# A change to a kernel

A Trainium2 kernel in Tile. Each change is traced through the code before it is run; then its result is given, and at the end why.

## The inputs

From the reference program:

~~~python
D_MODEL = 2048
BATCH = 1
SEQ = 256
DEPTH = 1
LRU_WIDTH = D_MODEL
LRU_HEADS = 16
LRU_HEAD_DIM = LRU_WIDTH // LRU_HEADS
CONV_W = 4
LRU_C = 8.0
HEAD_DIM = 128
N_Q_HEADS = 16
N_KV_HEADS = 4
GQA_GROUP = N_Q_HEADS // N_KV_HEADS
WINDOW = 128
ATTN_WIDTH = N_Q_HEADS * HEAD_DIM
KV_WIDTH = N_KV_HEADS * HEAD_DIM
N_BRANCHES = 2
C_IN = 2 * LRU_WIDTH + ATTN_WIDTH + 2 * KV_WIDTH + N_BRANCHES * D_MODEL
SPLITS = tuple(np.cumsum([LRU_WIDTH, LRU_WIDTH, ATTN_WIDTH, KV_WIDTH, KV_WIDTH]).tolist())
FFN_HIDDEN = int(math.ceil(8 * D_MODEL / 3 / 256) * 256)
N_MOD = 6
EPS = 1e-6
kernel_name = "hybrid_rglru_swa_sink_adaln_block"
_drawn_inputs = setup_inputs
def setup_inputs(seed: int = 0) -> dict:
    key = jax.random.key(seed)
    ks = jax.random.split(key, 24)
    f32 = jnp.float32
    def nrm(k, shape, scale):
        return jax.random.normal(k, shape, f32) * scale
    a0 = jax.random.uniform(ks[11], (DEPTH, LRU_WIDTH), f32, 0.9, 0.999)
    p0 = a0 ** (1.0 / LRU_C)
    lru_lambda = jnp.log(p0) - jnp.log1p(-p0)
    return {
        "x": nrm(ks[0], (BATCH, SEQ, D_MODEL), 1.0),
        "c": nrm(ks[1], (BATCH, D_MODEL), 1.0),
        "ada_w": nrm(ks[2], (DEPTH, D_MODEL, N_MOD * D_MODEL), D_MODEL ** -0.5),
        "ada_b": nrm(ks[3], (DEPTH, N_MOD * D_MODEL), 0.01),
        "norm1_g": 1.0 + nrm(ks[4], (DEPTH, D_MODEL), 0.02),
        "w_in": nrm(ks[5], (DEPTH, D_MODEL, C_IN), D_MODEL ** -0.5),
        "b_in": nrm(ks[6], (DEPTH, C_IN), 0.01),
        "conv_w": nrm(ks[7], (DEPTH, CONV_W, LRU_WIDTH), CONV_W ** -0.5),
        "conv_b": nrm(ks[8], (DEPTH, LRU_WIDTH), 0.01),
        "lru_wa": nrm(ks[9], (DEPTH, LRU_HEADS, LRU_HEAD_DIM, LRU_HEAD_DIM), LRU_HEAD_DIM ** -0.5),
        "lru_ba": nrm(ks[10], (DEPTH, LRU_WIDTH), 0.01),
        "lru_wx": nrm(ks[12], (DEPTH, LRU_HEADS, LRU_HEAD_DIM, LRU_HEAD_DIM), LRU_HEAD_DIM ** -0.5),
        "lru_bx": nrm(ks[13], (DEPTH, LRU_WIDTH), 0.01),
        "lru_lambda": lru_lambda,
        "sinks": nrm(ks[14], (DEPTH, N_Q_HEADS), 0.5),
        "w_lru_out": nrm(ks[15], (DEPTH, LRU_WIDTH, D_MODEL), LRU_WIDTH ** -0.5),
        "w_attn_out": nrm(ks[16], (DEPTH, ATTN_WIDTH, D_MODEL), ATTN_WIDTH ** -0.5),
        "w_o": nrm(ks[17], (DEPTH, D_MODEL, D_MODEL), D_MODEL ** -0.5),
        "norm2_g": 1.0 + nrm(ks[18], (DEPTH, D_MODEL), 0.02),
        "w_ffn_in": nrm(ks[19], (DEPTH, D_MODEL, 2 * FFN_HIDDEN), D_MODEL ** -0.5),
        "w_ffn_out": nrm(ks[20], (DEPTH, FFN_HIDDEN, D_MODEL), FFN_HIDDEN ** -0.5),
        "final_g": 1.0 + nrm(ks[21], (D_MODEL,), 0.02),
    }
def setup_inputs(seed=0):
    import zlib
    import numpy as np
    out = dict(_drawn_inputs(seed))
    spreads = {}
    factors = {'ada_b': 2.782,
     'norm1_g': 4.259,
     'b_in': 4.816,
     'conv_b': 5.821,
     'lru_ba': 40.35,
     'lru_bx': 27.97,
     'sinks': 7.97,
     'norm2_g': 4.583,
     'final_g': 7.701}
    for name, (base, spread) in spreads.items():
        noise = np.random.default_rng([zlib.crc32(name.encode()), seed]).standard_normal(out[name].shape)
        drawn = base * np.exp(spread * noise) if base else spread * noise
        out[name] = __import__('jax').numpy.asarray(drawn.astype(out[name].dtype))
    for name, factor in factors.items():
        out[name] = (out[name] * factor).astype(out[name].dtype)
    return out
~~~

## The kernel

This version passes the check below. Parts that the changes do not touch are left out, as marked.

~~~python
import math
from contextlib import ExitStack
import concourse.bass as bass
import concourse.tile as tile
from concourse import mybir
from concourse.masks import make_identity
from concourse._compat import with_exitstack
F32 = mybir.dt.float32
F32R = mybir.dt.float32r
AF = mybir.ActivationFunctionType
ALU = mybir.AluOpType
AX = mybir.AxisListType
PSUM = bass.MemoryType.PSUM
P = 128
D = 2048
S = 256
NK = D // P
HID = 5632
NH = HID // P
EPS = 1e-6
NEG = -1.0e30
QK = 128 ** -0.5
CH = 1024
V_C, V_N1, V_N2 = 0, 16, 32
V_BIN = 48
V_CW = V_BIN + 88
V_CB = V_CW + 64
V_BA, V_BX, V_LAM = V_CB + 16, V_CB + 32, V_CB + 48
V_ADA = V_CB + 64
V_SINK = V_ADA + 96
NV = V_SINK + 16
SL_U, SL_LG, SL_Q, SL_K, SL_V, SL_GL, SL_GA = 0, 4, 8, 12, 13, 14, 18
ADA_T = (0, 1, 2, 3, 4)
AHEAD, N_HI, N_LO, N_ADA, N_B4 = 6, 4, 3, 2, 25
N_K = 1
N_WARM = (6, 15, 5)
N_PIECES, N_F, K_FIRST = 3, 4, 2
H_0 = 2.0
H_US = 0.07
AHEAD_T = 2.5
SLACK = (2.0, 2.0)
LATE = 1.0
T_START = (31.0, 33.0)
N_SPARE = 5
T_PE, T_DVE, T_ACT, T_DMA = 2.62 / 1024, 1.13 / 1024, 0.95 / 1024, 1.46 / 1024
@with_exitstack
def hybrid_layer(
    ctx: ExitStack, tc, vecs, x_t, ada_k, ada_t, ada_g, w_in, bv_row, bm_row, bg_row, lru_w, w_lru, w_att, w_o,
    w_f1, w_f2a, w_f2b, w_f2c, fg_row, out,
):
    nc = tc.nc
    ctx.enter_context(tc.manual_schedule())
    const = ctx.enter_context(tc.tile_pool(name="const", bufs=1))
    wp = ctx.enter_context(tc.tile_pool(name="wp", bufs=1))
    hp = ctx.enter_context(tc.tile_pool(name="hp", bufs=1))
    bp = ctx.enter_context(tc.tile_pool(name="bp", bufs=N_B4))
    ap_ = ctx.enter_context(tc.tile_pool(name="ap", bufs=1))
    sp = ctx.enter_context(tc.tile_pool(name="sp", bufs=2))
    ps_w = ctx.enter_context(tc.tile_pool(name="ps_w", bufs=4, space=PSUM))
    ps_m = ctx.enter_context(tc.tile_pool(name="ps_m", bufs=4, space=PSUM))
    dp = ctx.enter_context(tc.tile_pool(name="dp", bufs=1, space=bass.MemoryType.DRAM))
    used = {"b4": 0, "m": 0}
    room = {"b4": N_B4 - 1, "m": 4}
    def free(b4=0, m=0):
        used["b4"] -= b4
        used["m"] -= m
    def b4(name, dt=F32, shape=(4, S)):
        used["b4"] += 1
        return bp.tile([P, *shape], dt, tag="b4", name=name)
    def wtile(name):
        return ps_w.tile([P, 2, S], F32, tag="w", name=name)
    def mtile(name):
        used["m"] += 1
        return ps_m.tile([P, 512], F32, tag="m", name=name)
    def f32(ap):
        return ap.bitcast(F32)
    def rows(t):
        return slice(t * P, (t + 1) * P)
    def early_root():
        nc.scalar.activation(sp.tile([P, 1], F32, tag="st", name="early"), eps_t, AF.Sqrt)
    vec = const.tile([P, NV], F32, name="vec")
    nc.sync.dma_start(vec, vecs)
    def load_x(name):
        ts = []
        for q in range(4):
            t = b4(f"{name}{q}")
            nc.sync.dma_start(t, x_t[:, 4 * q:4 * q + 4, :])
            ts.append(t)
        return ts
    xT = load_x("xT")
    first = [b4(f"ak{i}", F32, (NK // 2, P)) for i in range(2)]
    for i in range(2):
        nc.sync.dma_start(first[i], ada_k[i])
    ones = const.tile([P, P], F32, name="ones")
    nc.vector.memset(ones, 1.0)
    eps_t = const.tile([P, 1], F32, name="eps_t")
    nc.vector.memset(eps_t, EPS)
    ident = const.tile([P, P], F32, name="ident")
    make_identity(nc, ident)
    def keep_warm(n):
        warm = mtile("warm")
        for _ in range(n):
            nc.tensor.matmul(warm[:, 0:P], lhsT=ones, rhs=ones, start=True, stop=True)
        free(m=1)
    keep_warm(N_WARM[0])
    cact = const.tile([P, NK], F32, name="cact")
    nc.scalar.activation(cact, vec[:, V_C:V_C + NK], AF.Silu)
    early_root()
    crow = ap_.tile([P, D], F32, tag="pal", name="crow")
    c_ps = []
    for i in range(4):
        cs = slice(i * 512, (i + 1) * 512)
        nc.vector.tensor_tensor(
            crow[:, cs].rearrange("p (j n) -> p j n", n=P), ident.unsqueeze(1).broadcast_to([P, 4, P]),
            cact[:, 4 * i:4 * i + 4].unsqueeze(2).broadcast_to([P, 4, P]), op=ALU.mult,
        )
        c_ps.append(mtile(f"c_ps{i}"))
        nc.tensor.matmul(c_ps[i], lhsT=ones, rhs=crow[:, cs], start=True, stop=True)
    sqx = [b4(f"sqx{q}") for q in range(4)]
    def squares(q):
        for h in ((slice(0, 4),) if q < 3 else (slice(0, 2), slice(2, 4))):
            nc.scalar.activation(sqx[q][:, h, :], xT[q][:, h, :], AF.Square)
        a = sqx[q]
        for n in (2, 1):
            nc.vector.tensor_tensor(a[:, 0:n, :], a[:, 0:n, :], a[:, n:2 * n, :], op=ALU.add)
        if q in (1, 2):
            nc.vector.tensor_tensor(a[:, 0, :], a[:, 0, :], sqx[q - 1][:, 0, :], op=ALU.add)
    def c_rows(a, b):
        for i in range(a, b):
            nc.vector.tensor_copy(crow[:, i * 512:(i + 1) * 512], c_ps[i])
            free(m=1)
    keep_warm(N_WARM[1])
    c_rows(0, 1)
    squares(0)
# ... lines 135 to 138 left out
    squares(3)
    sc_ps = wtile("sc_ps")[:, 0, 0:P]
    def sum_first(a, b):
        for k in range(a, b):
            nc.tensor.matmul(
                sc_ps, lhsT=cact[:, k:k + 1].broadcast_to([P, P]), rhs=first[k // 8][:, k % 8, :],
                start=k == 0, stop=k == NK - 1,
            )
    clock = {"pe": 0.0, "dve": 0.0, "act": 0.0, "dma": 0.0, "slack": SLACK[0]}
    def charge(dve=0.0, act=0.0):
        clock["dve"] = max(clock["dve"], clock["pe"]) + dve
        clock["act"] = max(clock["act"], clock["pe"]) + act
    def load_time(cols):
        clock["dma"] = max(clock["dma"], clock["pe"]) + cols * T_DMA
        return clock["dma"] + 2
# ... lines 154 to 156 left out
    def run_posts():
        for g in list(posts):
            try:
                charge(*next(g))
            except StopIteration:
                posts.remove(g)
    class Side:
        def __init__(self, gen, most=1):
            self.gen, self.most = gen, most
            self.cost = next(gen)
        def fits(self):
            c = self.cost
            return all(n == 0 or used[k] + n <= room[k] for k, n in zip(("b4", "m"), c[2:4])) and (len(c) < 5 or c[4]())
        def advance(self, force=False):
            if self.cost is None or not (force or self.fits()):
                return False
            charge(*self.cost[:2])
            self.cost = next(self.gen, None)
            return True
        def finish_to(self, there):
            while not there():
                assert self.advance(True)
        def finish(self, meanwhile):
            while self.cost is not None:
                if not self.advance():
                    clock["pe"] += 1
                    meanwhile()
    def run_sides(end):
        for s in sides:
            for _ in range(s.most):
                if s.cost is None:
                    break
                if max(clock["dve"], clock["pe"]) + s.cost[0] > end + clock["slack"]:
                    if s.fits():
                        return
                    break
                if max(clock["act"], clock["pe"]) + s.cost[1] > end + clock["slack"] or not s.advance():
                    break
    items = []
    live = {}
    at = {"load": 0, "hi": 0, "lo": 0}
    def do_load(i):
        src, cols = items[i][0], items[i][1]
        raw = wp.tile([P, CH], F32, tag="raw", name=f"raw{i}", bufs=AHEAD - 1)
        nc.sync.dma_start(raw[:, :cols], src)
        live[i] = [raw, None, None, load_time(cols)]
    def do_hi(i):
        cols, keep = items[i][1], items[i][4]
        if keep:
            hi = b4(f"hi{i}", F32R, (CH,))
        else:
            hi = wp.tile([P, CH], F32R, tag="hi", name=f"hi{i}", bufs=N_HI)
        nc.scalar.copy(hi[:, :cols], live[i][0][:, :cols])
        clock["act"] = max(clock["act"], live[i][3])
        charge(0, cols * T_ACT)
        live[i][1], live[i][3] = hi, clock["act"]
    def do_lo(i):
        cols, keep = items[i][1], items[i][4]
        if keep:
            lo = b4(f"lo{i}", F32R, (CH,))
        else:
            lo = wp.tile([P, CH], F32R, tag="lo", name=f"lo{i}", bufs=N_LO)
        raw, hi = live[i][0], live[i][1]
        nc.vector.tensor_tensor(lo[:, :cols], raw[:, :cols], f32(hi[:, :cols]), op=ALU.subtract)
        clock["dve"] = max(clock["dve"], live[i][3])
        charge(cols * T_DVE, 0)
        live[i][2], live[i][3] = lo, clock["dve"]
        live[i][0] = None
    def upto(what, fn, n):
        while at[what] < min(n, len(items)):
            fn(at[what])
            at[what] += 1
    def step(i):
# ... lines 230 to 242 left out
        if post is not None:
            posts.append(post())
    def in_rows_of(bank):
        return bank.rearrange("p j n -> p (j n)")
    def mm3(ps, l, r, start, stop):
        (lh, ll), (rh, rl) = l, r
        nc.tensor.matmul(ps, lhsT=lh, rhs=rh, start=start, stop=False, skip_group_check=True)
        nc.tensor.matmul(ps, lhsT=lh, rhs=rl, start=False, stop=False, skip_group_check=True)
        nc.tensor.matmul(ps, lhsT=ll, rhs=rh, start=False, stop=stop, skip_group_check=True)
    def add_slab(slab, name, act, k0, k1, post, in_rows=False, before=None, late=0):
        banks = []
        def products(a, b):
            def go(hi, lo):
                if a == k0 + late and before is not None:
                    before()
                if a == k0:
                    banks.extend(wtile(f"{name}_{k0}_{i}") for i in range(2))
                parts = [(kt, f) for kt in range(a, b) for f in range(2 if in_rows else 4)]
                if b == k1:
                    parts.sort(key=lambda p: p[1])
                for kt, f in parts:
                    first, last = kt == k0, kt == k1 - 1
                    ah, al = act(kt)
                    c0 = (kt - a) * 512
                    if in_rows:
                        w = (hi[:, c0:c0 + 512], lo[:, c0:c0 + 512])
                        mm3(banks[f].rearrange("p j n -> p (j n)"), (ah[:, rows(f)], al[:, rows(f)]), w, first, last)
                    else:
                        cs = slice(c0 + f * P, c0 + (f + 1) * P)
                        mm3(banks[f // 2][:, f % 2, :], (hi[:, cs], lo[:, cs]), (ah, al), first and f % 2 == 0, last)
            return go
        for a in range(k0, k1, 2):
            b = min(a + 2, k1)
            items.append((
                slab[:, a * 512:b * 512], (b - a) * 512, products(a, b), (lambda: post(banks)) if b == k1 else None,
                False, 1,
            ))
    modc = const.tile([P, 6, NK], F32, name="modc")
    class Halves:
        def __init__(self, srcs):
            self.srcs, self.got, self.n, self.own = srcs, [], 0, 0
            self.spare, self.limit, self.ahead = lambda: False, len(srcs), AHEAD_T
        def fetch(self):
            while self.n < min(len(self.srcs), self.limit) and clock["dma"] < clock["pe"] + self.ahead:
                if self.own < N_ADA:
                    t = wp.tile([P, CH], F32, tag="araw", name=f"aw{self.n}", bufs=N_ADA)
# ... lines 289 to 298 left out
        def here(self):
            return bool(self.got) and self.got[0][2] < clock["pe"] + LATE
        def take(self):
            t, kind, _ = self.got.pop(0)
            if kind == "own":
                self.own -= 1
            else:
                free(b4=1)
            return t
    cols_done = set()
# ... lines 309 to 329 left out
    h_both = hp.tile([P, NK, 2, S], F32R, tag="h", name="h_both")
    h_hi, h_lo = h_both[:, :, 0, :], h_both[:, :, 1, :]
    def hact(kt):
        while kt not in h_done:
            if not hmod.advance() and not ada.advance():
                clock["pe"] += 1
                halves.fetch()
        return h_hi[:, kt, :], h_lo[:, kt, :]
    normed = set()
    h_done = set()
    def x_norm(kt, n):
        x = xT[kt // 4][:, kt % 4:kt % 4 + n, :]
        nc.vector.tensor_tensor(x, x, rx.unsqueeze(1).broadcast_to([P, n, S]), op=ALU.mult)
        normed.update(range(kt, kt + n))
    hx = {}
    def h_f32(kt):
        tj = hx[kt] = sp.tile([P, S], F32, tag="t2", name=f"hx{kt}")
        nc.scalar.activation(
            tj, xT[kt // 4][:, kt % 4, :], AF.Identity, bias=modc[:, 0, kt:kt + 1], scale=modc[:, 1, kt:kt + 1],
        )
    def h_low(kt):
        nc.vector.tensor_tensor(h_lo[:, kt, :], hx[kt], f32(h_hi[:, kt, :]), op=ALU.subtract)
        h_done.add(kt)
    def modulated():
        for kt in range(2):
# ... lines 355 to 363 left out
        for kt in range(2, NK):
# ... lines 365 to 373 left out
        free(b4=4)
        make_mask()
    START = [s + g for g in range(4) for s in (SL_U, SL_LG)] + [SL_K, SL_V] + list(range(SL_Q, SL_Q + 4))
    ready = set()
    acc, ga = {}, {}
    def start_post(i, s):
        def post(banks):
            if i == 0:
                acc[s] = b4(f"acc{s}")
            a = acc[s]
            if i > 0:
                for b in range(2):
                    a2 = a[:, 2 * b:2 * b + 2, :]
                    nc.vector.tensor_tensor(a2, banks[b], a2, op=ALU.add)
                yield 1.2, 0
            elif s == SL_V:
                for b in range(2):
                    nc.vector.tensor_tensor(
                        a[:, 2 * b:2 * b + 2, :], banks[b], bvb[0].rearrange("p (j n) -> p j n", n=S), op=ALU.add
                    )
                yield 1.2, 0
            else:
                for f in range(4):
                    v = V_BIN + 4 * s + f
                    nc.scalar.activation(a[:, f, :], banks[f // 2][:, f % 2, :], AF.Identity, bias=vec[:, v:v + 1])
                yield 0, 1.6
            if i == 0 and s == SL_V:
                free(b4=1)
            if i == N_PIECES - 1:
                ready.add(s)
        return post
    def piece_ready(i):
        def before():
            if i == N_PIECES - 1:
                sides[:0] = mix
                halves.spare = lambda: False
                clock["slack"] = SLACK[1]
        return before
    bvb = []
    def load_bias():
        bvb.append(b4("bvb", F32, (512,)))
        nc.sync.dma_start(bvb[0], bv_row.partition_broadcast(P))
    class First:
        def __init__(self, slabs):
            self.slabs, self.w, self.banks = slabs, {}, []
        def load(self, kt):
            for n, s in enumerate(self.slabs):
                if n % 2 == 0:
                    t = b4(f"wf{kt}{n}", F32, (2, 512))
                self.w[kt, n] = t[:, n % 2, :]
                nc.sync.dma_start(t[:, n % 2, :], w_in[s][:, kt * 512:(kt + 1) * 512])
# ... lines 425 to 437 left out
        def post(self, n):
            for _ in start_post(0, self.slabs[n])(self.banks[n]):
                pass
            if n > 1:
                free(m=2)
# ... lines 443 to 465 left out
    def ada_rows():
# ... lines 467 to 471 left out
        pa = ap_.tile([P, D], F32, tag="pal", name="pa")
        nc.gpsimd.memset(pa, 0.0)
        nc.sync.dma_start(pa[0:1, :], bg_row)
        for kt in range(NK):
# ... lines 476 to 491 left out
    nsp = const.tile([P, NK], F32, name="nsp")
    psp = const.tile([P, NK], F32, name="psp")
    def decay(_):
        lam = vec[:, V_LAM:V_LAM + NK]
        e_ = sp.tile([P, NK], F32, tag="sm", name="e_")
        z_ = sp.tile([P, NK], F32, tag="sm2", name="z_")
        w_ = sp.tile([P, NK], F32, tag="sm3", name="w_")
# ... lines 499 to 502 left out
        nc.scalar.activation(z_, z_, AF.Exp, scale=-1.0)
# ... lines 504 to 522 left out
    def lru(g):
# ... lines 524 to 541 left out
        waiting = []
        def sigmoids():
            for ps, dst, i, vb in waiting:
                for j in range(2):
                    h = 4 * g + 2 * i + j
                    nc.scalar.activation(dst[:, 2 * i + j, :], ps[:, j, :], AF.Sigmoid, bias=vec[:, vb + h:vb + h + 1])
            waiting.clear()
            free(m=2)
        for i in range(2):
# ... lines 551 to 553 left out
            for w, dst, vb in ((0, r, V_BA), (1, ig, V_BX)):
                ps = mtile(f"lr{g}{w}{i}").rearrange("p (j n) -> p j n", n=S)
                for j in range(2):
# ... lines 557 to 559 left out
                    )
                waiting.append((ps, dst, i, vb))
        free(b4=1)
        yield 0, 1.4
# ... lines 564 to 586 left out
        free(b4=5)
# ... lines 588 to 593 left out
        free(b4=1)
        y_hi[g], y_lo[g] = yh, yl
    masks = []
    def make_mask():
        mask = sp.tile([P, 256], F32, tag="rx", name="mask", bufs=1)
        masks.append(mask)
        nc.vector.memset(mask, 0.0)
        nc.gpsimd.affine_select(
            out=mask[:, 0:P], in_=mask[:, 0:P], compare_op=ALU.is_gt, fill=NEG, base=0,
            pattern=[[1, P]], channel_multiplier=-1,
        )
        nc.gpsimd.affine_select(
            out=mask[:, P:256], in_=mask[:, P:256], compare_op=ALU.is_ge, fill=NEG, base=0,
            pattern=[[-1, P]], channel_multiplier=1,
        )
    at_hi, at_lo = {}, {}
    def attention(g):
# ... lines 611 to 615 left out
        for blk in range(2):
# ... lines 617 to 639 left out
            mx = sp.tile([P, 4], F32, tag="mx", name=f"mx{g}{blk}")
            nm = sp.tile([P, 4], F32, tag="nm", name=f"nm{g}{blk}")
            den = sp.tile([P, 4], F32, tag="den", name=f"den{g}{blk}")
            es = sp.tile([P, 4], F32, tag="es", name=f"es{g}{blk}")
# ... lines 644 to 650 left out
            for j in range(4):
                nc.scalar.activation(sc[:, j, :], sc[:, j, :], AF.Exp, bias=nm[:, j:j + 1], accum_out=den[:, j:j + 1])
            yield 0.8 + 0.3 * blk, 0
            nc.vector.tensor_tensor(den, den, es, op=ALU.add)
            nc.vector.reciprocal(den, den)
            for j in range(4):
                nc.vector.tensor_scalar(sc[:, j, :], sc[:, j, :], den[:, j:j + 1], None, op0=ALU.mult)
            yield 0, 0, 0, blk + 1
            pts, pTs = [], []
            for kb in range(blk + 1):
                pt = mtile(f"pt{g}{blk}{kb}")
                for j in range(4):
                    nc.tensor.transpose(pt[:, j * P:(j + 1) * P], sc[:, j, kb * P:(kb + 1) * P], ident)
                pts.append(pt)
            yield 0, 0.55 * (blk + 1)
            for kb in range(blk + 1):
                pT = sp.tile([P, 512], F32, tag="t2", name=f"pT{g}{blk}{kb}")
                nc.scalar.copy(pT, pts[kb])
                pTs.append(pT)
            free(m=blk + 1)
            yield 0, 0, 0, 1
            po = mtile(f"o{g}{blk}")
            for kb in range(blk + 1):
                nc.tensor.matmul(po, lhsT=vt[:, kb, g * P:(g + 1) * P], rhs=pTs[kb], start=kb == 0, stop=kb == blk)
            pov = po.rearrange("p (j n) -> p j n", n=P)
            dst = slice(blk * P, (blk + 1) * P)
            yield 0, 0.55
            nc.scalar.copy(oh[:, :, dst], pov)
            yield 0.6, 0
            nc.vector.tensor_tensor(ol[:, :, dst], pov, f32(oh[:, :, dst]), op=ALU.subtract)
            free(m=1)
        free(b4=2)
        at_hi[g], at_lo[g] = oh, ol
    def mixers(todo):
        for f, g in todo:
            yield from f(g)
    gl, m_hi, m_lo = {}, {}, {}
    bias = {}
    def load_gate_bias(s):
        def before():
            bias[s] = sp.tile([P, 512], F32, tag="bm", name=f"bm{s}", bufs=1)
            nc.sync.dma_start(bias[s], bm_row[(s - SL_GL) * 512:(s - SL_GL + 1) * 512].partition_broadcast(P))
        return before
    def gate_post(s, i, to):
        def post(banks):
            dst, b = b4(f"gate{s}", F32, (2, 512)), bias.pop(s)
            for t in range(2):
                nc.vector.tensor_tensor(dst[:, t, :], in_rows_of(banks[t]), b, op=ALU.add)
            yield 1.4, 0
            nc.scalar.activation(dst, dst, AF.Sigmoid)
            to[i] = dst
            yield 0, 1.1
        return post
    def gated(banks, g):
        for t in range(2):
            nc.vector.tensor_tensor(g[:, t, :], in_rows_of(banks[t]), g[:, t, :], op=ALU.mult)
    def lru_post(s):
        def post(banks):
            if s == 3:
                free(b4=8)
                halves.spare = lambda: len(halves.got) - halves.own < N_SPARE and (
                    len(at_lo) == 4 or used["b4"] + 4 <= room["b4"]
                )
            gated(banks, gl[s])
            yield 1.4, 0
        return post
    def turned(rows_, name):
        pts = [mtile(f"{name}{i}").rearrange("p (j n) -> p j n", n=S) for i in range(2)]
        for j in range(4):
            for t in range(2):
                nc.tensor.transpose(pts[j // 2][:, j % 2, rows(t)], rows_[:, t, j * P:(j + 1) * P], ident)
        return pts
    def parts_of(pts, hi, lo):
        for i in range(2):
            nc.scalar.copy(hi[:, 2 * i:2 * i + 2, :], pts[i])
        yield 0, 1.2
        for i in range(2):
            nc.vector.tensor_tensor(lo[:, 2 * i:2 * i + 2, :], pts[i], f32(hi[:, 2 * i:2 * i + 2, :]), op=ALU.subtract)
        free(m=2)
        yield 1.4, 0
    def att_post(s):
        def post(banks):
            gated(banks, ga[s])
            yield 1.4, 0
            nc.vector.tensor_tensor(ga[s], ga[s], gl[s], op=ALU.add)
            yield 1.13, 0
            yield 0, 0
            pts = turned(ga[s], f"mt{s}")
            yield 0, 0
            mh, ml = b4(f"mh{s}", F32R), b4(f"ml{s}", F32R)
            yield from parts_of(pts, mh, ml)
            m_hi[s], m_lo[s] = mh, ml
            free(b4=2)
        return post
    def force(g):
        return any([m.advance() for m in mix])
    def of(his, los, until=None):
        def act(kt):
            g = kt // 4
            while until is not None and g not in los:
                assert until(g), (used, [x.cost for x in mix])
            while until is None and g not in los:
                run_posts()
            return his[kt // 4][:, kt % 4, :], los[kt // 4][:, kt % 4, :]
        return act
    for i in range(4):
        add_slab(w_in[SL_GL + i], f"wgl{i}", hact, 0, NK, gate_post(SL_GL + i, i, gl), True, load_gate_bias(SL_GL + i), 4)
    yact = of(y_hi, y_lo, lambda g: force(g))
    aact = of(at_hi, at_lo, lambda g: force(g))
    for s in range(4):
        add_slab(w_lru[s], f"wl{s}", yact, 0, NK, lru_post(s), True)
    for i in range(4):
        add_slab(w_in[SL_GA + i], f"wga{i}", hact, 0, NK, gate_post(SL_GA + i, i, ga), True, load_gate_bias(SL_GA + i), 4)
    for s in range(4):
        add_slab(w_att[s], f"wa{s}", aact, 0, NK, att_post(s), True)
    x1d = dp.tile([S, D], F32, name="x1d")
    x1T, second = [], {}
    def o_post(s):
        def post(banks):
            if s == 0:
                x1T.extend(load_x("x1T"))
                second["fs"] = b4("fs2")
            if s == 3:
                second_norm(banks)
                return
            if s == 2:
                early_root()
            yield 0, 0
            for f in range(4):
                xf = x1T[s][:, f, :]
                nc.vector.scalar_tensor_tensor(
                    xf, banks[f // 2][:, f % 2, :], modc[:, 2, 4 * s + f:4 * s + f + 1], xf,
                    op0=ALU.mult, op1=ALU.add,
                )
            yield 1.3, 0
            sq = b4(f"sq{s}")
            nc.scalar.activation(sq, x1T[s], AF.Square)
            yield 0, 0.95
            nc.vector.tensor_reduce(second["fs"][:, s, :], sq.rearrange("p k s -> p s k"), axis=AX.X, op=ALU.add)
            yield 1.14, 0
        return post
    mact = of(m_hi, m_lo)
    def x_first():
        ada.finish(halves.fetch)
    for s in range(4):
        add_slab(w_o[s], f"wo{s}", mact, 0, NK, o_post(s), before=x_first if s == 3 else None)
    pts = {}
    def rows_of(i, of_w=False):
        s, t = divmod(i, 2)
        pt = wtile(f"ptx{i}").rearrange("p j n -> p (j n)") if of_w else mtile(f"ptx{i}")
        for j in range(4):
            nc.tensor.transpose(pt[:, j * P:(j + 1) * P], x1T[s][:, j, rows(t)], ident)
        pts[i] = (pt, 0 if of_w else 1)
    def rows_out(i):
        s, t = divmod(i, 2)
        pt, m = pts.pop(i)
        xr = b4(f"xr{i}", F32, (512,))
        nc.scalar.copy(xr, pt)
        nc.sync.dma_start(x1d[rows(t), s * 512:(s + 1) * 512], xr)
        free(b4=1, m=m)
    h2 = {}
    def second_norm(banks):
        sides[:] = [ada_ffn]
        fs = second["fs"]
        both = h2["both"] = hp.tile([P, NK, 2, S], F32R, tag="h", name="h2_both")
        hh, hl = both[:, :, 0, :], both[:, :, 1, :]
        ps = mtile("r2_ps")[:, 0:S]
        for s in range(3):
            nc.tensor.matmul(ps, lhsT=ones, rhs=fs[:, s, :], start=s == 0, stop=False, skip_group_check=True)
        sq = b4("sq3")
        for f in range(4):
            xf = x1T[3][:, f, :]
            nc.vector.scalar_tensor_tensor(
                xf, banks[f // 2][:, f % 2, :], modc[:, 2, 12 + f:13 + f], xf, op0=ALU.mult, op1=ALU.add
            )
            nc.scalar.activation(sq[:, f, :], xf, AF.Square)
        for f in range(4):
            nc.tensor.matmul(ps, lhsT=ones, rhs=sq[:, f, :], start=False, stop=f == 3, skip_group_check=True)
        r2 = b4("r2")[:, 0, :]
        nc.scalar.activation(r2, ps, AF.Sqrt, bias=eps_t, scale=1.0 / D)
        nc.vector.reciprocal(r2, r2)
        free(m=1)
        for i in range(6):
            rows_of(i, i in (3, 4))
        for i in range(4):
            rows_out(i)
            if i < 2:
                rows_of(6 + i)
        def scaled(p):
            for kt in (2 * p, 2 * p + 1):
                xk = x1T[kt // 4][:, kt % 4, :]
                nc.vector.scalar_tensor_tensor(xk, xk, modc[:, 4, kt:kt + 1], r2, op0=ALU.mult, op1=ALU.mult)
        def high(p):
            for kt in (2 * p, 2 * p + 1):
                nc.scalar.activation(
                    hh[:, kt, :], x1T[kt // 4][:, kt % 4, :], AF.Identity, bias=modc[:, 3, kt:kt + 1]
                )
        def low(p):
            for kt in (2 * p, 2 * p + 1):
                nc.vector.scalar_tensor_tensor(
                    hl[:, kt, :], x1T[kt // 4][:, kt % 4, :], modc[:, 3, kt:kt + 1], f32(hh[:, kt, :]),
                    op0=ALU.add, op1=ALU.subtract,
                )
        def rest():
            for p in range(NK // 2):
                if 0 < p < 4:
                    rows_out(4 + p)
                for stage, ahead in ((low, 2), (scaled, 3), (high, 3)):
                    if p + ahead < NK // 2:
                        stage(p + ahead)
                yield 1.33, 1.4
        scaled(0)
        high(0)
        rows_out(4)
        low(0)
        scaled(1)
        high(1)
        low(1)
        scaled(2)
        high(2)
        charge(3.5, 1.6)
        posts.append(rest())
    f_hi, f_lo, silu = {}, {}, {}
    def h2act(kt):
        return h2["both"][:, kt, 0, :], h2["both"][:, kt, 1, :]
    def gate_f_post(s):
        def post(banks):
            sg = silu[s] = b4(f"sg{s}", F32, (2, 512))
            for t in range(2):
                nc.scalar.activation(sg[:, t, :], in_rows_of(banks[t]), AF.Silu)
            yield 0, 1.3
        return post
    def up_f_post(s):
        def post(banks):
            sg = silu.pop(s)
            for t in range(2):
                nc.vector.tensor_tensor(sg[:, t, :], in_rows_of(banks[t]), sg[:, t, :], op=ALU.mult)
            yield 1.4, 0
            yield 0, 0
            pts = turned(sg, f"ft{s}_")
            yield 0, 0
            fh, fl = b4(f"fh{s}", F32R), b4(f"fl{s}", F32R)
            yield from parts_of(pts, fh, fl)
            f_hi[s], f_lo[s] = fh, fl
        return post
    for s in range(11):
        add_slab(w_f1[s], f"fg{s}", h2act, 0, NK, gate_f_post(s), True)
        add_slab(w_f1[11 + s], f"fu{s}", h2act, 0, NK, up_f_post(s), True)
    fact = of(f_hi, f_lo)
    fin = {}
    def last_first():
        ada_ffn.finish(streams[-1].fetch)
        last = hp.tile([P, 4, D], F32, tag="h", name="last")
        fin["x2"], fin["fg"] = last[:, 0:2, :], last[:, 2, :]
        fin["ss"] = const.tile([P, 2, 5], F32, name="ss3")
        for n in range(3):
            for t in range(2):
                pool, tag = ((ps_w, "w"), (ps_m, "m"))[n // 2]
                fin[t, n] = pool.tile([P, 512], F32, tag=tag, name=f"pf{t}{n}")
    def fetch_last():
        yield 0, 0
        nc.sync.dma_start(fin["fg"], fg_row.partition_broadcast(P))
        for t in range(2):
            yield 0, 0
            nc.sync.dma_start(fin["x2"][:, t, :], x1d[rows(t), :])
    N_HOLD = 4
    EARLY = NH - 2 * N_HOLD
    def out_products(jobs, t2=(0, 1), hold=None, after=None):
        def go(hi, lo):
            if hold is not None:
                hold.extend((hi, lo, j) for j in jobs)
            if jobs[0][0] == 0 and jobs[0][1] == 0:
                last_first()
                sides.append(Side(fetch_last()))
            for t in t2:
                for kt in sorted({j[0] for j in jobs}):
                    ah, al = fact(kt)
                    mine = [j for j in jobs if j[0] == kt]
                    for k, (l, w) in enumerate(((ah, hi), (ah, lo), (al, hi))):
                        for _, n, c0 in mine:
                            if (t, n) not in fin:
                                fin[t, n] = mtile(f"pl{t}")
                            nc.tensor.matmul(
                                fin[t, n], lhsT=l[:, rows(t)], rhs=w[:, c0:c0 + 512], start=kt == 0 and k == 0,
                                stop=kt == (EARLY if (t, n) == (1, 3) else NH) - 1 and k == 2,
                            )
            if after is not None:
                after()
        return go
    def add_block(t, ps, c0, cols, dst=None):
        x2 = fin["x2"][:, t, c0:c0 + cols]
        y = sp.tile([P, 512], F32, tag="t2", name=f"y{t}_{c0}")[:, :cols]
        nc.vector.tensor_tensor(y, ps, bcs[5][:, c0:c0 + cols], op=ALU.mult)
        dst = x2 if dst is None else dst
        nc.vector.tensor_tensor(dst, y, x2, op=ALU.add)
        return y, dst
    def residual(t, n):
        y, x2 = add_block(t, fin[t, n], n * 512, 512)
        yield
        nc.scalar.activation(y, x2, AF.Square, accum_out=fin["ss"][:, t, n:n + 1])
    def first_blocks():
        for n in range(3):
            for t in range(2):
                g = residual(t, n)
                next(g)
                yield 1.2, 0
                next(g, None)
                yield 0, 0.7
        for t in range(2):
            x2 = fin["x2"][:, t, :3 * 512]
            nc.vector.tensor_tensor(x2, x2, fin["fg"][:, :3 * 512], op=ALU.mult)
            yield 1.7, 0
    for kt in range(0, NH, 2):
        for i in range(2):
            items.append((w_f2a[kt + i], CH, out_products([(kt + i, 0, 0), (kt + i, 1, 512)]), None, False, 1))
        items.append((
            w_f2b[kt // 2], CH, out_products([(kt, 2, 0), (kt + 1, 2, 512)]),
            first_blocks if kt == NH - 2 else None, False, 1,
        ))
    held = []
    def root(t, ss, bias):
        r = sp.tile([P, 1], F32, tag="r3", name=f"r3{t}")
        nc.scalar.activation(r, ss, AF.Sqrt, bias=bias, scale=1.0 / D)
        return r
    def finish_first():
        for _ in residual(0, 3):
            pass
        st = sp.tile([P, 1], F32, tag="st", name="st30")
        nc.vector.tensor_reduce(st, fin["ss"][:, 0, 0:4], axis=AX.X, op=ALU.add)
        r = root(0, st, eps_t)
        nc.vector.reciprocal(r, r)
        x2, fg, o = fin["x2"][:, 0, :], fin["fg"], out[rows(0), :]
# ... lines 983 to 987 left out
    def early_rows():
        add_block(1, fin[1, 3], 3 * 512, 512)
        early_root()
        yield 1.2, 0
    def last_rows():
        for i in range(2):
            ps = fin["late", i] = wtile(f"late{i}")[:, 0, :]
            for n, (hi, lo, (kt, _, c0)) in enumerate(held):
                mm3(
                    ps, [a[:, rows(1)] for a in fact(kt)], [w[:, c0 + i * 256:c0 + (i + 1) * 256] for w in (hi, lo)],
                    n == 0, n == len(held) - 1,
                )
    def finish_last():
# ... lines 1001 to 1006 left out
        nc.scalar.activation(y, z, AF.Square, accum_out=ss[:, 4:5])
        pre = sp.tile([P, 1], F32, tag="st", name="st31")
# ... lines 1009 to 1024 left out
    for kt in range(0, NH, 2):
# ... lines 1026 to 1039 left out
    halves = Halves([
        ada_t[ADA_T.index(m), kt, :, j * CH:(j + 1) * CH] for group in cols for j in range(2) for m, kt in group
    ])
    ada = Side(ada_cols(cols, halves), 3)
    hmod = Side(modulated(), 2)
    def fetch_to(n):
        halves.spare, halves.limit, halves.ahead = lambda: halves.n < n, n, 1e9
        halves.fetch()
    fetch_to(2)
# ... lines 1049 to 1051 left out
    sum_first(0, NK // 2)
    ssc = mtile("ssc")
    for t in range(2):
        for q in (2, 3):
            nc.tensor.matmul(
                ssc[:, t:t + 1], lhsT=sqx[q][:, 0, rows(t)], rhs=ones[:, 0:1], start=q == 2, stop=q == 3,
                skip_group_check=True,
            )
    rc = sp.tile([P, 2], F32, tag="rc", name="rc")
    nc.scalar.activation(rc, ssc[:, 0:2], AF.Sqrt, bias=eps_t, scale=1.0 / D)
    free(m=1)
    sum_first(NK // 2, NK)
    def until(cols):
        while not cols <= cols_done:
            ada.advance(True)
    ada.advance(True)
    ada.advance(True)
    nc.vector.reciprocal(rc, rc)
    diag = sqx[0][:, 2, :]
    nc.vector.tensor_scalar(diag[:, rows(0)], ident, rc[:, 0:1], None, op0=ALU.mult)
    nc.scalar.activation(diag[:, rows(1)], ident, AF.Copy, scale=rc[:, 1:2])
    rx_ps = mtile("rx_ps")[:, 0:S]
    nc.tensor.matmul(rx_ps, lhsT=ones, rhs=diag, start=True, stop=True)
    keep_warm(N_WARM[2])
    rx = sp.tile([P, S], F32, tag="rx", name="rx", bufs=1)
    nc.scalar.copy(rx, rx_ps)
    dst = modc[:, 1, 0:1]
    nc.vector.tensor_tensor_reduce(
        out=sqx[0][:, 1, 0:P], in0=sc_ps, in1=ident, op0=ALU.mult, op1=ALU.add, scale=1.0,
        scalar=vec[:, V_ADA + NK:V_ADA + NK + 1], accum_out=dst,
    )
    nc.vector.scalar_tensor_tensor(dst, dst, 1.0, vec[:, V_N1:V_N1 + 1], op0=ALU.add, op1=ALU.mult)
    cols_done.add((1, 0))
    until({(0, 0)})
    x0 = xT[0][:, 0, :]
    nc.vector.scalar_tensor_tensor(x0, x0, dst, rx_ps, op0=ALU.mult, op1=ALU.mult)
    hx[0] = sp.tile([P, S], F32, tag="t2", name="hx0")
    nc.vector.tensor_scalar(hx[0], x0, modc[:, 0, 0:1], None, op0=ALU.add)
    normed.update((0, 1))
    free(b4=6, m=1)
    for n in range(N_F):
        begin.products(0, n)
    for _ in range(3):
        hmod.advance(True)
    upto("load", do_load, 2)
    until({(0, 1), (1, 1)})
    hmod.advance(True)
    fetch_to(10)
    for n in range(N_F):
# ... lines 1101 to 1104 left out
    upto("lo", do_lo, 1)
    hmod.advance(True)
    for n in range(2):
        begin.post(n)
# ... lines 1109 to 1118 left out
    halves.spare = lambda: len(halves.got) - halves.own < N_SPARE
    halves.limit, halves.ahead = len(halves.srcs), AHEAD_T
    streams.append(halves)
    sides.extend((hmod, ada, ada_ffn))
    for i in range(len(items)):
        step(i)
    finish_first()
    finish_last()
def _layout(i):
    import numpy as np
    f = lambda n: np.asarray(i[n])
    col = lambda v: v.reshape(-1, P).T
    def slabs(w):
        n = w.shape[1] // 512
        return w.reshape(NK, P, n, 512).transpose(2, 1, 0, 3).reshape(n, P, NK * 512)
    def pairs(w):
        return w.reshape(NH // 2, 2, P, 512).transpose(0, 2, 1, 3).reshape(NH // 2, P, CH)
    ada_w, ada_b = f("ada_w")[0], f("ada_b")[0]
    vecs = np.concatenate(
        [col(f("c")[0]), col(f("norm1_g")[0]), col(f("norm2_g")[0]), col(f("b_in")[0])]
        + [col(f("conv_w")[0, k]) for k in range(4)]
        + [col(f("conv_b")[0]), col(f("lru_ba")[0]), col(f("lru_bx")[0]), col(f("lru_lambda")[0]), col(ada_b)]
        + [np.broadcast_to(f("sinks")[0], (P, 16))],
        axis=1,
    )
    a_t = np.stack([ada_w[:, m * D:(m + 1) * D].T.reshape(NK, P, D) for m in ADA_T])
    lru = np.stack([f("lru_wa")[0], f("lru_wx")[0]]).reshape(2, 4, 4, P, P).transpose(1, 3, 0, 2, 4)
    w2 = f("w_ffn_out")[0]
    a_k = ada_w[:, D:D + P].reshape(2, NK // 2, P, P).transpose(0, 2, 1, 3)
    made = {
        "vecs": vecs, "x_t": f("x")[0].T.reshape(NK, P, S).transpose(1, 0, 2), "ada_k": a_k,
        "ada_t": a_t, "ada_g": ada_w[:, 5 * D:].reshape(NK, P, D),
        "w_in": slabs(f("w_in")[0]), "bv_row": f("b_in")[0, 6656:7168], "bm_row": f("b_in")[0, 7168:], "bg_row": ada_b[None, 5 * D:], "lru_w": lru,
        "w_lru": slabs(f("w_lru_out")[0]), "w_att": slabs(f("w_attn_out")[0]), "w_o": slabs(f("w_o")[0]),
        "w_f1": slabs(f("w_ffn_in")[0]), "w_f2a": w2[:, :CH].reshape(NH, P, CH),
        "w_f2b": pairs(w2[:, CH:CH + 512]), "w_f2c": pairs(w2[:, CH + 512:]),
        "fg_row": f("final_g"),
    }
    return {k: np.ascontiguousarray(v) for k, v in made.items()}
def kernel(**inputs):
    import concourse.bacc as _bacc
    from concourse.bass_utils import run_bass_kernel_spmd as _run
    nc = _bacc.Bacc("TRN2", target_bir_lowering=False, num_devices=1)
    arrays, args = {}, []
    for name, a in _layout(inputs).items():
        arrays[f"in_{name}_dram"] = a
        args.append(
            nc.dram_tensor(f"in_{name}_dram", a.shape, mybir.dt.from_np(a.dtype), kind="ExternalInput").ap()
        )
    args.append(nc.dram_tensor("out_dram", (S, D), F32, kind="ExternalOutput").ap())
    with tile.TileContext(nc) as tc:
        hybrid_layer(tc, *args)
    r = _run(nc, [arrays], core_ids=[0])
    return r.results[0]["out_dram"].reshape(1, S, D)
~~~

## The check

Each version is built for the chip and then run in the instruction-level simulator with its race detector on. The run must end, and the outputs must be finite and agree with the reference within bounds. A version can fail by a data race, a semaphore race, a deadlock, NaN or inf, wrong values, a read of memory that it has not written, or a refusal by the build. The simulator fills memory that was never written with NaN and refuses most reads of bytes that still belong to an earlier tile. Tile gives a tile its slot at its first write; tiles of one tag take their slots in the order in which the code first writes them, while other ready work may be reordered; a deadlock over slots is found when the kernel is built.

## Change 1, to the kernel above

~~~diff
--- before.py
+++ after.py
@@ -34,6 +34,7 @@
 AHEAD, N_HI, N_LO, N_ADA, N_B4 = 6, 4, 3, 2, 25
 N_K = 1
 N_WARM = (6, 15, 5)
+N_WARM_2 = (2, 5)
 N_PIECES, N_F, K_FIRST = 3, 4, 2
 H_0 = 2.0
 H_US = 0.07
@@ -45,7 +46,7 @@
 T_PE, T_DVE, T_ACT, T_DMA = 2.62 / 1024, 1.13 / 1024, 0.95 / 1024, 1.46 / 1024
 @with_exitstack
 def hybrid_layer(
-    ctx: ExitStack, tc, vecs, x_t, ada_k, ada_t, ada_g, w_in, bv_row, bm_row, bg_row, lru_w, w_lru, w_att, w_o,
+    ctx: ExitStack, tc, vecs, x_t, x_r, ada_k, ada_t, ada_g, w_in, bv_row, bm_row, bg_row, lru_w, w_lru, w_att, w_o,
     w_f1, w_f2a, w_f2b, w_f2c, fg_row, out,
 ):
     nc = tc.nc
@@ -97,11 +98,11 @@
     nc.vector.memset(eps_t, EPS)
     ident = const.tile([P, P], F32, name="ident")
     make_identity(nc, ident)
-    def keep_warm(n):
-        warm = mtile("warm")
+    def keep_warm(n, of_w=False):
+        warm = in_rows_of(wtile("warm")) if of_w else mtile("warm")
         for _ in range(n):
             nc.tensor.matmul(warm[:, 0:P], lhsT=ones, rhs=ones, start=True, stop=True)
-        free(m=1)
+        free(m=0 if of_w else 1)
     keep_warm(N_WARM[0])
     cact = const.tile([P, NK], F32, name="cact")
     nc.scalar.activation(cact, vec[:, V_C:V_C + NK], AF.Silu)
@@ -761,112 +762,142 @@
         add_slab(w_lru[s], f"wl{s}", yact, 0, NK, lru_post(s), True)
     for i in range(4):
         add_slab(w_in[SL_GA + i], f"wga{i}", hact, 0, NK, gate_post(SL_GA + i, i, ga), True, load_gate_bias(SL_GA + i), 4)
+    g1 = []
+    g1d = dp.tile([NK, P], F32, name="g1d")
+    def gate_rows():
+        while not {(2, kt) for kt in range(NK)} <= cols_done:
+            ada.advance(True)
+        ps = mtile("g1_ps")
+        nc.tensor.transpose(ps[0:NK, 0:P], modc[:, 2, :], ident)
+        row = sp.tile([P, S], F32, tag="t2", name="g1_row")
+        nc.scalar.copy(row[0:NK, 0:P], ps[0:NK, 0:P])
+        free(m=1)
+        nc.sync.dma_start(g1d, row[0:NK, 0:P])
+        for i in range(2):
+            g1.append(b4(f"g1{i}", F32, (CH,)))
+            nc.sync.dma_start(
+                g1[i], g1d[8 * i:8 * i + 8, :].rearrange("k p -> (k p)").partition_broadcast(P)
+            )
     for s in range(4):
         add_slab(w_att[s], f"wa{s}", aact, 0, NK, att_post(s), True)
     x1d = dp.tile([S, D], F32, name="x1d")
-    x1T, second = [], {}
+    xr, x1T, pts = [], {}, {}
+    ss2 = const.tile([P, 2, 4], F32, name="ss2")
+    def load_rows():
+        for s in range(4):
+            xr.append(b4(f"xr{s}", F32, (2, 512)))
+            nc.sync.dma_start(xr[s], x_r[:, s * 512:(s + 1) * 512].rearrange("(t p) n -> p t n", p=P))
+    def w_o_first():
+        load_rows()
+        gate_rows()
+    def keep_rows(s):
+        nc.sync.dma_start(x1d[:, s * 512:(s + 1) * 512].rearrange("(t p) n -> p t n", p=P), xr[s])
+    def g1_of(s):
+        return g1[s // 2][:, s % 2 * 512:(s % 2 + 1) * 512]
     def o_post(s):
         def post(banks):
-            if s == 0:
-                x1T.extend(load_x("x1T"))
-                second["fs"] = b4("fs2")
             if s == 3:
                 second_norm(banks)
                 return
             if s == 2:
                 early_root()
-            yield 0, 0
-            for f in range(4):
-                xf = x1T[s][:, f, :]
-                nc.vector.scalar_tensor_tensor(
-                    xf, banks[f // 2][:, f % 2, :], modc[:, 2, 4 * s + f:4 * s + f + 1], xf,
-                    op0=ALU.mult, op1=ALU.add,
-                )
-            yield 1.3, 0
-            sq = b4(f"sq{s}")
-            nc.scalar.activation(sq, x1T[s], AF.Square)
-            yield 0, 0.95
-            nc.vector.tensor_reduce(second["fs"][:, s, :], sq.rearrange("p k s -> p s k"), axis=AX.X, op=ALU.add)
-            yield 1.14, 0
+            y = b4(f"yo{s}", F32, (2, 512))
+            for t in range(2):
+                nc.vector.tensor_tensor(y[:, t, :], in_rows_of(banks[t]), g1_of(s), op=ALU.mult)
+            yield 1.4, 0
+            nc.vector.tensor_tensor(xr[s], xr[s], y, op=ALU.add)
+            yield 1.13, 0
+            for t in range(2):
+                nc.scalar.activation(y[:, t, :], xr[s][:, t, :], AF.Square, accum_out=ss2[:, t, s:s + 1])
+            keep_rows(s)
+            free(b4=1)
+            yield 0, 1.6
         return post
     mact = of(m_hi, m_lo)
     def x_first():
         ada.finish(halves.fetch)
     for s in range(4):
-        add_slab(w_o[s], f"wo{s}", mact, 0, NK, o_post(s), before=x_first if s == 3 else None)
-    pts = {}
-    def rows_of(i, of_w=False):
-        s, t = divmod(i, 2)
-        pt = wtile(f"ptx{i}").rearrange("p j n -> p (j n)") if of_w else mtile(f"ptx{i}")
-        for j in range(4):
-            nc.tensor.transpose(pt[:, j * P:(j + 1) * P], x1T[s][:, j, rows(t)], ident)
-        pts[i] = (pt, 0 if of_w else 1)
-    def rows_out(i):
-        s, t = divmod(i, 2)
-        pt, m = pts.pop(i)
-        xr = b4(f"xr{i}", F32, (512,))
-        nc.scalar.copy(xr, pt)
-        nc.sync.dma_start(x1d[rows(t), s * 512:(s + 1) * 512], xr)
-        free(b4=1, m=m)
+        add_slab(w_o[s], f"wo{s}", mact, 0, NK, o_post(s), True, (w_o_first, None, None, x_first)[s], 6 if s == 0 else 0)
+    def turn(p, of_w=False):
+        pt = wtile(f"pt{p}") if of_w else mtile(f"pt{p}").rearrange("p (j n) -> p j n", n=S)
+        for j in range(2):
+            for t in range(2):
+                c = (2 * p + j) % 4 * P
+                nc.tensor.transpose(pt[:, j, rows(t)], xr[p // 2][:, t, c:c + P], ident)
+        pts[p] = (pt, 0 if of_w else 1)
+    def turned_copy(p, eng):
+        pt, m = pts.pop(p)
+        x1T[p] = b4(f"x1T{p}", F32, (2, S))
+        eng(x1T[p], pt)
+        free(m=m)
     h2 = {}
     def second_norm(banks):
         sides[:] = [ada_ffn]
-        fs = second["fs"]
         both = h2["both"] = hp.tile([P, NK, 2, S], F32R, tag="h", name="h2_both")
         hh, hl = both[:, :, 0, :], both[:, :, 1, :]
-        ps = mtile("r2_ps")[:, 0:S]
-        for s in range(3):
-            nc.tensor.matmul(ps, lhsT=ones, rhs=fs[:, s, :], start=s == 0, stop=False, skip_group_check=True)
-        sq = b4("sq3")
-        for f in range(4):
-            xf = x1T[3][:, f, :]
-            nc.vector.scalar_tensor_tensor(
-                xf, banks[f // 2][:, f % 2, :], modc[:, 2, 12 + f:13 + f], xf, op0=ALU.mult, op1=ALU.add
-            )
-            nc.scalar.activation(sq[:, f, :], xf, AF.Square)
-        for f in range(4):
-            nc.tensor.matmul(ps, lhsT=ones, rhs=sq[:, f, :], start=False, stop=f == 3, skip_group_check=True)
-        r2 = b4("r2")[:, 0, :]
-        nc.scalar.activation(r2, ps, AF.Sqrt, bias=eps_t, scale=1.0 / D)
-        nc.vector.reciprocal(r2, r2)
-        free(m=1)
-        for i in range(6):
-            rows_of(i, i in (3, 4))
-        for i in range(4):
-            rows_out(i)
-            if i < 2:
-                rows_of(6 + i)
-        def scaled(p):
-            for kt in (2 * p, 2 * p + 1):
-                xk = x1T[kt // 4][:, kt % 4, :]
-                nc.vector.scalar_tensor_tensor(xk, xk, modc[:, 4, kt:kt + 1], r2, op0=ALU.mult, op1=ALU.mult)
+        for p in range(4):
+            turn(p)
+        y = b4("yo3", F32, (2, 512))
+        for t in range(2):
+            nc.vector.tensor_tensor(y[:, t, :], in_rows_of(banks[t]), g1_of(3), op=ALU.mult)
+            nc.vector.tensor_tensor(xr[3][:, t, :], xr[3][:, t, :], y[:, t, :], op=ALU.add)
+            nc.scalar.activation(y[:, t, :], xr[3][:, t, :], AF.Square, accum_out=ss2[:, t, 3:4])
+            if t == 0:
+                turned_copy(0, nc.scalar.copy)
+        keep_rows(3)
+        turn(4, True)
+        sr = sp.tile([P, 2], F32, tag="rc", name="sr")
+        turned_copy(1, nc.vector.tensor_copy)
+        nc.vector.tensor_reduce(sr, ss2, axis=AX.X, op=ALU.add)
+        nc.scalar.activation(sr, sr, AF.Sqrt, bias=eps_t, scale=1.0 / D)
+        nc.vector.reciprocal(sr, sr)
+        turn(5)
+        turn(6)
+        r2, diag = b4("r2")[:, 0, :], y[:, 0, 0:S]
+        nc.vector.tensor_scalar(diag[:, rows(0)], ident, sr[:, 0:1], None, op0=ALU.mult)
+        nc.scalar.activation(diag[:, rows(1)], ident, AF.Copy, scale=sr[:, 1:2])
+        r2_ps = wtile("r2_ps")[:, 0, :]
+        keep_warm(N_WARM_2[0], True)
+        nc.tensor.matmul(r2_ps, lhsT=ones, rhs=diag, start=True, stop=True)
+        keep_warm(N_WARM_2[1], True)
+        def scaled(p, r):
+            if p in pts:
+                (pt, m), x1T[p] = pts.pop(p), b4(f"x1T{p}", F32, (2, S))
+            else:
+                pt, m = x1T[p], 0
+            for j in range(2):
+                nc.vector.scalar_tensor_tensor(
+                    x1T[p][:, j, :], pt[:, j, :], modc[:, 4, 2 * p + j:2 * p + j + 1], r, op0=ALU.mult, op1=ALU.mult
+                )
+            free(m=m)
         def high(p):
-            for kt in (2 * p, 2 * p + 1):
-                nc.scalar.activation(
-                    hh[:, kt, :], x1T[kt // 4][:, kt % 4, :], AF.Identity, bias=modc[:, 3, kt:kt + 1]
-                )
+            for j in range(2):
+                kt = 2 * p + j
+                nc.scalar.activation(hh[:, kt, :], x1T[p][:, j, :], AF.Identity, bias=modc[:, 3, kt:kt + 1])
         def low(p):
-            for kt in (2 * p, 2 * p + 1):
+            for j in range(2):
+                kt = 2 * p + j
                 nc.vector.scalar_tensor_tensor(
-                    hl[:, kt, :], x1T[kt // 4][:, kt % 4, :], modc[:, 3, kt:kt + 1], f32(hh[:, kt, :]),
+                    hl[:, kt, :], x1T[p][:, j, :], modc[:, 3, kt:kt + 1], f32(hh[:, kt, :]),
                     op0=ALU.add, op1=ALU.subtract,
                 )
         def rest():
+            turn(7)
             for p in range(NK // 2):
-                if 0 < p < 4:
-                    rows_out(4 + p)
-                for stage, ahead in ((low, 2), (scaled, 3), (high, 3)):
-                    if p + ahead < NK // 2:
-                        stage(p + ahead)
+                if p + 2 < NK // 2:
+                    low(p + 2)
+                if p + 3 < NK // 2:
+                    scaled(p + 3, r2)
+                    high(p + 3)
                 yield 1.33, 1.4
-        scaled(0)
+        scaled(0, r2_ps)
         high(0)
-        rows_out(4)
+        nc.scalar.copy(r2, r2_ps)
         low(0)
-        scaled(1)
+        scaled(1, r2)
         high(1)
         low(1)
-        scaled(2)
+        scaled(2, r2)
         high(2)
         charge(3.5, 1.6)
         posts.append(rest())
@@ -1146,7 +1177,7 @@
     w2 = f("w_ffn_out")[0]
     a_k = ada_w[:, D:D + P].reshape(2, NK // 2, P, P).transpose(0, 2, 1, 3)
     made = {
-        "vecs": vecs, "x_t": f("x")[0].T.reshape(NK, P, S).transpose(1, 0, 2), "ada_k": a_k,
+        "vecs": vecs, "x_t": f("x")[0].T.reshape(NK, P, S).transpose(1, 0, 2), "x_r": f("x")[0], "ada_k": a_k,
         "ada_t": a_t, "ada_g": ada_w[:, 5 * D:].reshape(NK, P, D),
         "w_in": slabs(f("w_in")[0]), "bv_row": f("b_in")[0, 6656:7168], "bm_row": f("b_in")[0, 7168:], "bg_row": ada_b[None, 5 * D:], "lru_w": lru,
         "w_lru": slabs(f("w_lru_out")[0]), "w_att": slabs(f("w_attn_out")[0]), "w_o": slabs(f("w_o")[0]),
~~~

### Trace

**Step 1. The hunks in order.**
- `N_WARM_2` is a new constant, and argument `x_r` follows `x_t`.
- `keep_warm(n, of_w)` may take a `w` bank instead of an `m` bank.
- `gate_rows` is new: PSUM `g1_ps` (tag `m`), SBUF `g1_row` (tag `t2`), DRAM `g1d` [16,128], two `b4` tiles `g1`.
- `xr` is four `b4` tiles (2,512). `x1T` becomes a dict of eight (2,256) tiles, and `ss2` is [P,2,4].
- `o_post` works in token rows. The `w_o` slabs pass `in_rows=True`, with `w_o_first` at late 6.
- `turn` and `turned_copy` replace `rows_of` and `rows_out`; `second_norm` is rewritten.
- `_layout` adds `x_r`.

**Step 2. Argument order and names.** `made` has `"x_t"`, then `"x_r"`, then `"ada_k"`. The signature has the same order, and `kernel` passes arguments in dict order. `f("x")[0]` is (256, 2048), which fits `x_r[:, s*512:(s+1)*512].rearrange("(t p) n -> p t n", p=P)` into [128,2,512]. `keep_warm` uses `in_rows_of`, which is defined further down. The early calls have `of_w=False`, so the conditional never evaluates it; it exists by `second_norm`. `second` and `load_x("x1T")` have no remaining printed reader.

**Step 3. Row form of `w_o`.** In `add_slab` with `in_rows`, `banks[f]` receives `ah[:, rows(f)]` as lhsT and 512 columns of weight. Bank t therefore holds tokens t*128..t*128+127 by 512 features, which is one 2 KiB bank. `y[:, t, :] = banks[t] * g1_of(s)` has one PSUM input and one SBUF input. `g1_of(3)` is `g1[1][:, 512:1024]`, features 1536..2047, so it matches slab 3. `late=6` is hit, since a runs 0, 2, 4, 6.

**Step 4. Does `g1` hold the right values before its read?** `nc.tensor.transpose(ps[0:NK, 0:P], modc[:, 2, :], ident)` turns [128,16] into [16,128]. Row k is feature tile k, and rows 8i..8i+7 flattened are features 1024i onward. The store to `g1d` and the two broadcast loads meet in DRAM. The Trainium skill states that a DMA reading what an earlier DMA wrote needs the first one's completion semaphore, whatever the queue. `g1d` is a pool tile, so the read-after-write is tracked and that wait is generated, as for `x1d`.

**Step 5. Is `modc[:, 2, :]` complete at that transpose?** `while not {(2, kt) for kt in range(NK)} <= cols_done: ada.advance(True)` demands all 16 columns. Previously `o_post(0)` needed only four of them, shortly afterwards. The forced advance skips `fits`, and `take` does `self.got.pop(0)`, which would raise an error on an empty list; an exhausted generator would spin. The order inside `ada_cols` and `cols` is left out, so whether the loop ever turns with nothing fetched cannot be settled. `ADA_T` contains 2, so the columns do exist, and this stays a residual risk.

**Step 6. `m` banks, four slots.** At a=6 of slab 0, `att_post(3)` may hold two through `turned`; `g1_ps` makes three. In `second_norm`, `turn(0..3)` take all four. `turned_copy(0)` reads out pt0 and `turned_copy(1)` reads out pt1 before `turn(5)` and `turn(6)` are written. `scaled(2, r2)` reads pt2 before `rest` starts with `turn(7)`. Every reuse has its last reader earlier in the code. The earlier version also reached four here, with `rows_of` 0, 1, 2 and 5. The count returns to zero through `free(m=m)` in `turned_copy` and `scaled`.

**Step 7. `w` banks, four slots.** Slab 3 holds two. First writes then come in the order pt4, warm, `r2_ps`, warm, because `r2_ps` is written only after the first `keep_warm`. Slab 2's two banks were read by `o_post(2)`. Slab 3's were read by the `yo3` multiplies above, and a warm bank has no reader. After that only pt4 stays live, until `scaled(4)` in the second trip of `rest`. The first FFN slab needs two banks, and three can be had.

**Step 8. Can PE wait in a circle?** PE order is turn 0–3, 4, 5, 6, warm, r2, warm. `turn(6)` reads `xr[3]` and needs pt1's bank. Both come from DVE work (`yo3`, `turned_copy(1)`) that depends only on slab 3's banks, `g1` and turns 0–3. `diag` depends on `sr`, and nothing there needs `r2_ps`. No circle forms.

**Step 9. Indices of `turn`.** p=0 reads `xr[0]` columns 0 and 128; p=3 reads `xr[1]` at 256 and 384; p=7 gives (14+j)%4 = 2, 3 of `xr[3]`. The result `[:, j, rows(t)]` is feature tile 2p+j, as `scaled` and `high` assume. Turns 0–3 run before slab 3's update, but touch only `xr[0]` and `xr[1]`.

**Step 10. Operands of `scaled`.** The skill's rule is that VectorE may take one tensor input from PSUM, and a second is read as zeros. `scaled(0, r2_ps)` takes `x1T[0]`, already copied to SBUF, plus PSUM. `scaled(1, r2)` is all SBUF. p≥2 takes PSUM `pt` plus SBUF `r2`, which `nc.scalar.copy(r2, r2_ps)` filled. The rule is kept in each.

**Step 11. Norm arithmetic.** `ss2[:, t, s]` is a row sum of squares for slab s. Slabs 0–2 are written by posts with three yields, with eight items of slab 3 ahead of the reduce; `step` is left out, but the older post had four. Reducing [P,2,4] along X gives [P,2]. `ones.T @ diag` spreads each token's 1/rms over all partitions. `diag` reuses `y[:, 0, 0:S]` after its Square, a tracked write-after-write.

**Step 12. `b4` slots, 25.** At a=6: six to eight `mh`/`ml`, two of `ga`/`gl`, four `xr`, two `g1` and up to five spare halves make at most 21; the attention outputs had their last reads in `w_att`. In `second_norm`: `xr` 4, `g1` 2, `yo3`, `r2` and `x1T` up to 8 make 16, with `mh`/`ml` finished. The counter `used` ends about six higher than before. Only the left-out `ada_rows` could be affected, through `fits`.

**Step 13. `rest` pace.** `low(0)` and `low(1)` come beforehand, then `low(p+2)` each trip, as in the older code, so `h2act` meets written tiles at the same rate. `x1d` gets all four slabs from `keep_rows` before `fetch_last`, and `xr` is not rewritten afterwards.

**Step 14. Weighing.** No printed line produces a fault. The riskiest new access is the transpose of `modc[:, 2, :]`; the `while not ... <= cols_done` loop guards it, with the forced fetch of step 5 unseen. Second is the four-bank use of `m`, closed by `turned_copy(0)`, `turned_copy(1)` and `scaled(2, r2)`. The forecast is that the version will pass.

Verdict before the run: it passes the check (chance of passing: 80 in 100).

### Result

The version passed the check. It also gave the right result on a Trainium2 chip.

## Why change 1 passed

A near version deadlocked:

~~~text
DeadlockException: Deadlock detected!
Tile warm_8050 (needed by I-8051, InstMatmult from kernel.py::104) is waiting for a slot of tag 'm' of pool 'ps_m' (bufs=4); all of that tag's slots are held by pt2_8005, pt3_8010, pt5_8036, pt6_8041.
Tile raw283_8140 (needed by I-8141, InstDMACopy from kernel.py::202) is waiting for a slot of tag 'raw' of pool 'wp' (bufs=5); all of that tag's slots are held by raw278_7940, raw279_7958, raw280_7976, raw281_8078, raw282_8110.
If the tiles on a line above must be live at the same time, raise bufs= for their tag or give some of them another tag.
  line 1200, in kernel: with tile.TileContext(nc) as tc:
~~~

From that version to this one:

~~~diff
--- before.py
+++ after.py
@@ -99,9 +99,9 @@
     ident = const.tile([P, P], F32, name="ident")
     make_identity(nc, ident)
-    def keep_warm(n):
-        warm = mtile("warm")
+    def keep_warm(n, of_w=False):
+        warm = in_rows_of(wtile("warm")) if of_w else mtile("warm")
         for _ in range(n):
             nc.tensor.matmul(warm[:, 0:P], lhsT=ones, rhs=ones, start=True, stop=True)
-        free(m=1)
+        free(m=0 if of_w else 1)
     keep_warm(N_WARM[0])
     cact = const.tile([P, NK], F32, name="cact")
@@ -818,5 +818,5 @@
         ada.finish(halves.fetch)
     for s in range(4):
-        add_slab(w_o[s], f"wo{s}", mact, 0, NK, o_post(s), True, (w_o_first, None, None, x_first)[s])
+        add_slab(w_o[s], f"wo{s}", mact, 0, NK, o_post(s), True, (w_o_first, None, None, x_first)[s], 6 if s == 0 else 0)
     def turn(p, of_w=False):
         pt = wtile(f"pt{p}") if of_w else mtile(f"pt{p}").rearrange("p (j n) -> p j n", n=S)
@@ -858,7 +858,7 @@
         nc.scalar.activation(diag[:, rows(1)], ident, AF.Copy, scale=sr[:, 1:2])
         r2_ps = wtile("r2_ps")[:, 0, :]
-        keep_warm(N_WARM_2[0])
+        keep_warm(N_WARM_2[0], True)
         nc.tensor.matmul(r2_ps, lhsT=ones, rhs=diag, start=True, stop=True)
-        keep_warm(N_WARM_2[1])
+        keep_warm(N_WARM_2[1], True)
         def scaled(p, r):
             if p in pts:
~~~

The tightest place is the `m` tag in `second_norm`, which has four slots. `turn(0)` to `turn(3)` fill them. `turned_copy(0, nc.scalar.copy)` and `turned_copy(1, nc.vector.tensor_copy)` release two, and `turn(5)` and `turn(6)` take those. From there pt2, pt3, pt5 and pt6 hold all four until `scaled(2, r2)` reads pt2, and `r2` needs `r2_ps`, whose matmul stands after the first warm-up.

`keep_warm(N_WARM_2[0], True)` keeps the warm-up out of that set: `in_rows_of(wtile("warm"))` takes a `w` bank, and `wtile` has four slots with slab 3's two banks already read by the `yo3` multiplies.

The near version called `keep_warm(N_WARM_2[0])`, so its warm tile asked for an `m` slot. The message lists the holders as pt2, pt3, pt5 and pt6. The circle is warm, then `r2_ps`, then `r2`, then `scaled(2, r2)`, which alone would release pt2. The `raw` line is likely a consequence. The rule, from the code and the message: a tile first written while its tag is full needs a holder whose last reader does not depend on it.

The trace in hindsight. The forecast was right. Steps 6 to 8 decided it: four `m` holders, the warm-ups on `w`, and a PE order without a circle.

Step 12 is right in "the counter `used` ends about six higher than before". By the printed lines the old path kept four x1T, `fs2`, three `sq`, `sq3` and `r2`, ten; the new one keeps four `xr`, two `g1`, `yo3`, `r2` and eight `x1T`, sixteen. That difference is six, so the count holds.

Step 6 says "`turned_copy(0)` reads out pt0 and `turned_copy(1)` reads out pt1 before `turn(5)`", which agrees with the code. 

Step 5 rested on the left-out `ada_cols` and `cols`, step 11 on `step`; the pass settles both doubts for this build.

To carry over. When filler matmuls or a new PSUM tile are placed between transposes and the scale that reads them, list the holders of its tag at its first write and check that one of them can be released without anything that depends on that write.
